# A change to a kernel

A Trainium2 kernel in Tile. Each change is traced through the code before it is run; then its result is given, and at the end why.

## The inputs

From the reference program:

~~~python
D_MODEL = 1024
BATCH = 1
SEQ = 2048
DEPTH = 1
D_MIX = D_MODEL
HG_WIDTH = D_MIX // 2
HG_HEAD_DIM = 128
HG_HEADS = HG_WIDTH // HG_HEAD_DIM
HG_CHUNK = 64
SW_WIDTH = D_MIX - HG_WIDTH
SW_HEAD_DIM = 64
SW_Q_HEADS = SW_WIDTH // SW_HEAD_DIM
SW_KV_HEADS = SW_Q_HEADS // 4
SW_KV_WIDTH = SW_KV_HEADS * SW_HEAD_DIM
WINDOW = 128
ROPE_THETA = 500000.0
ROPE_DIM = SW_HEAD_DIM // 4
DN_ALPHA = (2.0 * DEPTH) ** 0.25
DN_BETA = (8.0 * DEPTH) ** -0.25
LN_EPS = 1e-5
RMS_EPS = 1e-6
IN_SIZES = (HG_WIDTH, HG_WIDTH, HG_WIDTH, HG_WIDTH, SW_WIDTH, SW_KV_WIDTH, SW_KV_WIDTH, SW_WIDTH)
IN_WIDTH = sum(IN_SIZES)
IN_SPLITS = tuple(int(s) for s in np.cumsum(IN_SIZES)[:-1])
_first_inputs = first_inputs
_narrow_inputs = first_inputs
DEPTH_2 = 2
MIX_WIDTH = D_MODEL
BRANCH = MIX_WIDTH // 2
GLA_HEADS = 4
GLA_DK = BRANCH // 2 // GLA_HEADS
GLA_DV = BRANCH // GLA_HEADS
GLA_RANK = 16
GLA_TAU = 16.0
GLA_CHUNK = 64
SGU_GROUPS = 4
SGU_CHUNK = 128
RET_HEADS = 4
CHUNK = 64
def setup_inputs(seed=0):
    out = dict(first_inputs(seed))
    for name, value in second_inputs(seed + 1).items():
        if name != "x":
            out[name + "_2"] = value
    for name, value in third_inputs(seed + 2).items():
        if name != "x":
            out[name + "_3"] = value
    return out
def setup_inputs(seed=0):
    import zlib
    import numpy as np
    out = dict(_drawn_inputs(seed))
    spreads = {}
    factors = {'sinks': 2.676, 'l0_b_a_2': 3.179, 'l0_sgu_ln_b_2': 6.712, 'ml_b_i_3': 8.0}
    for name, (base, spread) in spreads.items():
        noise = np.random.default_rng([zlib.crc32(name.encode()), seed]).standard_normal(out[name].shape)
        drawn = base * np.exp(spread * noise) if base else spread * noise
        out[name] = __import__('jax').numpy.asarray(drawn.astype(out[name].dtype))
    for name, factor in factors.items():
        out[name] = (out[name] * factor).astype(out[name].dtype)
    return out
~~~

## The kernel

This version passes the check below. Parts that the changes do not touch are left out, as marked.

~~~python
from contextlib import ExitStack
import numpy as np
import concourse.bass as bass
import concourse.tile as tile
from concourse import mybir
from concourse._compat import with_exitstack
from concourse.masks import make_identity
F32 = mybir.dt.float32
F32R = mybir.dt.float32r
I32 = mybir.dt.int32
U8 = mybir.dt.uint8
BF16 = mybir.dt.bfloat16
AF = mybir.ActivationFunctionType
ALU = mybir.AluOpType
AX = mybir.AxisListType
PSUM = bass.MemoryType.PSUM
D = 1024
T = 2048
TB = 512
NB = T // TB
NEGB = -1e30
ALPHA1 = float(2.0 ** 0.25)
ALPHA2 = float(4.0 ** 0.25)
RS3 = float(0.375 ** 0.5)
def _r(a, b):
    return np.arange(a, b)
_RET_PERM = np.concatenate([_r(0, 16), _r(32, 48), _r(16, 32), _r(48, 64)])
def _retperm(base):
    return [np.concatenate([base + (2 * g + i) * 64 + _RET_PERM for i in range(2)]) for g in range(2)]
def _grp(base, n):
    return [_r(base + 128 * g, base + 128 * g + 128) for g in range(n)]
# ... lines 32 to 47 left out
def chunks_per_tile(n):
    return 8 if n == 128 else (4 if n == 256 else 2)
def pack_in(w, layer):
    w = np.asarray(w, dtype=np.float32)
    out = []
    for mode, cols in plan(layer):
        s = w[:, cols]
        n = len(cols)
        per = chunks_per_tile(n)
        s = s.reshape(8 // per, per, 128, n).transpose(0, 2, 1, 3).reshape(8 // per, 128, per * n)
        out.append(np.concatenate([s, np.zeros((8 // per, 128, 1024 - per * n), np.float32)], axis=2))
    return np.ascontiguousarray(np.concatenate(out, axis=0))
ORDER = {1: (4, 5, 6, 7, 0, 1, 2, 3), 2: (4, 5, 6, 7, 0, 1, 2, 3), 3: (4, 5, 6, 7, 0, 1, 2, 3), 4: (0, 1, 6, 7, 2, 3, 4, 5)}
def pack_out(w, layer):
    w = np.asarray(w, dtype=np.float32)
    w = w.reshape(8, 128, D)[list(ORDER[layer])]
    s = w.reshape(4, 2, 128, 2, 512).transpose(3, 0, 2, 1, 4).reshape(8, 128, 1024)
    return np.ascontiguousarray(s)
def _const_tables():
# ... lines 67 to 72 left out
    C = np.ones((128, T), f32)
    S = np.zeros((128, T), f32)
# ... lines 75 to 82 left out
    band = np.where((j > tq) & (j <= tq + 128), 0.0, NEGB).astype(f32)
# ... lines 84 to 109 left out
COLS = {}
# ... lines 111 to 116 left out
NCOL = _n
# ... lines 118 to 131 left out
    def put(name, a):
        o, w = COLS[name]
        a = np.asarray(a)
        cols[:a.shape[0], o:o + w] = a.reshape(a.shape[0], w)
# ... lines 136 to 175 left out
    bias = np.where(valid[:, None, :], g["att_rel_bias_3"][0][:, idx].transpose(1, 0, 2), np.float32(NEGB)).astype(f32)
# ... lines 177 to 185 left out
class Build:
    def __init__(self, ctx, tc, I, O, layers=(1, 2, 3, 4), nblk=NB):
        self.tc, self.nc, self.I, self.O = tc, tc.nc, I, O
        self.layers, self.nblk = layers, nblk
        pool = lambda name, bufs, **k: ctx.enter_context(tc.tile_pool(name=name, bufs=bufs, **k))
# ... lines 191 to 201 left out
    def const(self, shape, dt, name):
        return self.c1.tile(shape, dt, tag=name, name=name)
    def u(self, shape=(128, 512), dt=F32):
        return self.up.tile(list(shape), dt, tag="u", name="u")
    def t(self, shape=(128, 512), dt=F32):
        return self.tp.tile(list(shape), dt, tag="t", name="t")
    def g(self, shape=(128, 512)):
        return self.tp.tile(list(shape), F32, tag="g", name="g", bufs=2)
    def hp(self):
        return self.tc.high_priority(offset=2500)
    def later(self, n):
        return self.tc.high_priority(offset=-n)
    def tb(self):
        return self.tp.tile([128, 544], F32, tag="tb", name="tb", bufs=3)
    def pw(self):
        return self.tp.tile([128, 640], F32, tag="pw", name="pw", bufs=3)
    def big(self, i, shape, dt):
        return self.bp.tile(shape, dt, tag=f"big{i}", name="big")
    def s(self, n, tag):
        for w, bufs in ((8, 40), (16, 6), (24, 4), (32, 4), (64, 2)):
            if n <= w:
                return self.sp.tile([128, n], F32, tag=f"s{w}", name=tag, bufs=bufs)
    def acc(self):
        return self.ps_a.tile([128, 512], F32, tag="acc", name="acc")
    def mm(self):
        return self.ps_m.tile([128, 512], F32, tag="mm", name="mm")
    def col(self, name, i=0, n=1, p0=0, p1=128):
        o, w = COLS[name]
        return self.cols[p0:p1, o + i:o + i + n]
    def act(self, out, in_, f, scale=1.0, bias=0.0, accum=None):
        if isinstance(bias, float) and bias != 0.0:
            bias = self.cbias(bias)[:in_.shape[0]]
        if accum is None:
            return self.nc.scalar.activation(out, in_, f, bias=bias, scale=scale)
        return self.nc.scalar.activation(out, in_, f, bias=bias, scale=scale, accum_out=accum)
    def cbias(self, v):
        if v not in self.cb:
            t = self.const([128, 1], F32, f"cb{len(self.cb)}")
            self.nc.vector.memset(t, v)
            self.cb[v] = t
        return self.cb[v]
    def stt(self, out, in0, s, in1, op0, op1):
        return self.nc.vector.scalar_tensor_tensor(out, in0, s, in1, op0, op1)
    def tt(self, out, a, b, op, eng=None):
        return (eng or self.nc.vector).tensor_tensor(out, a, b, op)
    def ts(self, out, a, s1, s2, op0, op1=None, eng=None):
        eng = eng or self.nc.vector
        if op1 is None:
            return eng.tensor_scalar(out, a, s1, None, op0)
        return eng.tensor_scalar(out, a, s1, s2, op0, op1)
    def mmul(self, out, lhsT, rhs, start=True, stop=True):
        return self.nc.tensor.matmul(out, lhsT, rhs, start=start, stop=stop)
    def tr(self, out, in_):
        return self.nc.tensor.transpose(out, in_, self.ident)
    def rstd(self, y, v):
        q = self.s(v.shape[1], "nq")
        self.ts(y.bitcast(I32), v.bitcast(I32), -0.5, 1597463007.0, ALU.mult, ALU.add)
        self.stt(q, y, -0.5, y, ALU.mult, ALU.mult)
        self.tt(q, q, v, ALU.mult)
        self.stt(y, q, 1.5, y, ALU.add, ALU.mult)
        self.stt(q, y, RS3, y, ALU.mult, ALU.mult)
        self.tt(q, q, v, ALU.mult)
        self.stt(q, q, -1.25 / RS3, q, ALU.add, ALU.mult)
        self.stt(y, q, 1.875, y, ALU.add, ALU.mult)
# ... lines 266 to 297 left out
        self.kv = None
# ... lines 299 to 301 left out
        e0, e1, mx = self.s(4, "e0"), self.s(4, "e1"), self.s(4, "e2")
# ... lines 303 to 323 left out
        self.nsk = self.const([128, 8], F32, "nsk")
# ... lines 325 to 351 left out
    def weight(self, src, n=1024, eng=None):
        nc = self.nc
        with self.hp():
            st = self.wst.tile([128, n], F32, tag="wst", name="wst")
            nc.sync.dma_start(st, src[:, 0:n])
            hi = self.whl.tile([128, n], F32R, tag="whi", name="whi")
            lo = self.whl.tile([128, n], F32R, tag="wlo", name="wlo")
            nc.scalar.copy(hi, st)
            self.tt(lo, st, hi.bitcast(F32), ALU.subtract, eng)
        return hi, lo
    def next_w(self, n=1024, eng=None):
        w = self.weight(self.wi[self.wpos], n, eng)
        self.wpos += 1
        return w
    def group(self, ps, w, a, b):
        hi, lo = [x.rearrange("p (k c) -> p k c", k=8) for x in w]
        for k in range(8):
            self.mmul(ps[:, a:b], hi[:, k], self.ah[:, k, a:b], start=(k == 0), stop=False)
            self.mmul(ps[:, a:b], hi[:, k], self.al[:, k, a:b], start=False, stop=False)
            self.mmul(ps[:, a:b], lo[:, k], self.ah[:, k, a:b], start=False, stop=(k == 7))
    def in_b(self):
        ps = self.acc()
        self.group(ps, self.next_w(), 0, TB)
        return ps
    def in_b4(self):
        ps, ws = [], []
        for g in range(4):
            ps.append(self.acc())
            ws.append(self.next_w())
            self.group(ps[g], ws[g], 0, 256)
            if g < 2:
                self.flush()
        for g in range(4):
            self.group(ps[g], ws[g], 256, 512)
        self.flush()
        return ps
    def flush(self):
        if self.pending:
            self.pending.pop(0)()
    def in_a(self, n=512, hook=None):
        per = chunks_per_tile(n)
        acc = [self.acc() for _ in range(4)]
        for j in range(8 // per):
# ... lines 395 to 397 left out
            for t in range(4):
                c = slice(t * 128, t * 128 + 128)
                for i in range(per):
                    k = j * per + i
                    self.mmul(acc[t][:, 0:n], self.ah[:, k, c], hi[:, i], start=(k == 0), stop=False)
                    self.mmul(acc[t][:, 0:n], self.ah[:, k, c], lo[:, i], start=False, stop=False)
                    self.mmul(acc[t][:, 0:n], self.al[:, k, c], hi[:, i], start=False, stop=(k == 7))
            if hook:
                hook(j)
        return acc
    def gate(self, ps, out, half=0.5):
        with self.hp():
            self.act(out, ps, AF.Tanh, scale=half)
            self.stt(out, out, 1.0, ps, ALU.add, ALU.mult)
    def load_x(self, b):
        nc = self.nc
        for t in range(4):
            c = slice(t * 128, t * 128 + 128)
            for i in range(2):
                st = self.u()
                nc.sync.dma_start(st, self.I["xt"][b, t, :, i * 512:i * 512 + 512])
                h = self.ah[:, 4 * i:4 * i + 4, c]
                nc.scalar.copy(h, c4(st))
                self.tt(self.al[:, 4 * i:4 * i + 4, c], c4(st), h.bitcast(F32), ALU.subtract)
    def load_xr(self, b):
        self.xr = self.big(b % 2, [128, 4, D], F32)
        for t in range(4):
            self.nc.sync.dma_start(self.xr[:, t], self.I["xr"][b, t])
    def split_mix(self, p, views, scale):
        nc = self.nc
        ps = self.mm()
        for t in range(4):
            self.tr(ps[:, t * 128:t * 128 + 128], views[t])
        self.act(self.ah[:, p], ps, AF.Copy, scale=scale)
        self.stt(self.al[:, p], ps, scale, self.ah[:, p].bitcast(F32), ALU.mult, ALU.subtract)
    def split_ch(self, p, k):
        m = self.mix[:, (k - 4) * 1024 + 512:(k - 4) * 1024 + 1024]
        self.nc.scalar.copy(self.ah[:, p], m)
        self.tt(self.al[:, p], m, self.ah[:, p].bitcast(F32), ALU.subtract, self.nc.gpsimd)
    def mixv(self, t, k):
        return self.mix[:, t * 1024 + k * 128:t * 1024 + k * 128 + 128]
    def out_proj(self, layer, b, split):
# ... lines 440 to 443 left out
        if layer < 4:
            lng, lnb = [self.u() for _ in range(2)], [self.u() for _ in range(2)]
            for i in range(2):
                nc.sync.dma_start(lng[i], self.I["lnp"][2 * layer - 2:2 * layer - 1, i * 512:i * 512 + 512].partition_broadcast(128))
                nc.sync.dma_start(lnb[i], self.I["lnp"][2 * layer - 1:2 * layer, i * 512:i * 512 + 512].partition_broadcast(128))
        acc = [self.acc() for _ in range(4)]
        for j in range(4):
            hi, lo = self.weight(wo[j])
# ... lines 452 to 455 left out
            for i in range(2):
                for t in range(4):
                    self.out_mm(acc[t], t, 2 * j + i, hi[:, i], lo[:, i])
        sts = []
        for t in range(4):
            x = self.xr[:, t, 0:512]
            self.stt(x, x, alpha, acc[t], ALU.mult, ALU.add)
            if layer < 4:
                st = self.s(12, "bst")
                nc.vector.bn_stats(st[:, 0:6], x)
                sts.append(st)
        ws = []
        acc = [self.acc() for _ in range(4)]
        for j in range(4):
            hi, lo = self.weight(wo[4 + j])
            ws.append((hi.rearrange("p (k c) -> p k c", k=2), lo.rearrange("p (k c) -> p k c", k=2)))
            if j == 0:
                for i in range(2):
                    for t in range(4):
                        self.out_mm(acc[t], t, i, ws[0][0][:, i], ws[0][1][:, i])
        for t in range(4):
            for k in range(2, 8):
                hi, lo = ws[k // 2]
                self.out_mm(acc[t], t, k, hi[:, k % 2], lo[:, k % 2])
                if k == 4 and t > 1 and not last:
                    if t == 2:
# ... lines 482 to 484 left out
            x = self.xr[:, t, 512:1024]
            self.stt(x, x, alpha, acc[t], ALU.mult, ALU.add)
            if layer == 4:
                nc.sync.dma_start(self.O[b * TB + t * 128:b * TB + t * 128 + 128, :], self.xr[:, t])
# ... lines 489 to 495 left out
            if not last and t % 2 == 0:
                nm = self.s(1, "nm")
                self.stt(nm, mv[:, 0:1], -1.0, y, ALU.mult, ALU.mult)
                self.act(x, x, AF.Identity, scale=y, bias=nm)
                continue
            for i in range(2):
# ... lines 502 to 506 left out
        if not last:
            self.pending = [lambda: self.split_x(layer, 2, lng, lnb), lambda: self.split_done(layer, 3)]
            if layer == 3:
                self.pending.append(self.rms_row)
    def rms_row(self):
        ss = self.s(8, "ss8")
        for t in range(4):
            for i in range(2):
                sq = self.t()
                self.act(sq, self.xr[:, t, i * 512:i * 512 + 512], AF.Square, accum=ss[:, 4 * i + t:4 * i + t + 1])
        v = self.s(4, "v4")
        self.tt(v, ss[:, 0:4], ss[:, 4:8], ALU.add)
        self.ts(v, v, 1.0 / D, 1e-6, ALU.mult, ALU.add)
        self.rstd(self.rs[:, 0:4], v)
        self.rms_cols()
    def rms_cols(self):
        self.ts(self.rs[:, 4:8], self.rs[:, 0:4], 0.5, None, ALU.mult)
        self.tt(self.rs[:, 8:12], self.rs[:, 0:4], self.rs[:, 0:4], ALU.mult)
        ps = self.mm()
        for t in range(4):
            self.mmul(ps[:, t * 128:t * 128 + 128], self.rs[:, t:t + 1].to_broadcast([128, 128]), self.ident)
        self.RS = self.u()
        self.nc.scalar.copy(self.RS, ps)
# ... lines 530 to 543 left out
    def split_x(self, layer, t, lng, lnb):
        x = self.xr[:, t]
        c = slice(t * 128, t * 128 + 128)
        for j in range(2):
            ps = self.mm()
            for i in range(4):
                k = 4 * j + i
                self.tr(ps[:, i * 128:i * 128 + 128], x[:, k * 128:k * 128 + 128])
            f = self.t()
            for i in range(4):
                k = 8 * (layer - 1) + 4 * j + i
                o = slice(i * 128, i * 128 + 128)
                self.act(f[:, o], ps[:, o], AF.Identity, scale=self.lgn[:, k:k + 1], bias=self.lbn[:, k:k + 1])
            h = self.ah[:, 4 * j:4 * j + 4, c]
            self.nc.vector.tensor_copy(h, c4(f))
# ... lines 559 to 563 left out
    def split_done(self, layer, t):
        x = self.xr[:, t]
        c = slice(t * 128, t * 128 + 128)
        for j in range(2):
            ps = self.mm()
            for i in range(4):
                k = 4 * j + i
                self.tr(ps[:, i * 128:i * 128 + 128], x[:, k * 128:k * 128 + 128])
            h, l = self.ah[:, 4 * j:4 * j + 4, c], self.al[:, 4 * j:4 * j + 4, c]
            if layer < 3:
# ... lines 574 to 581 left out
    def out_mm(self, ps, t, k, hi, lo):
        c = slice(t * 128, t * 128 + 128)
        self.mmul(ps, self.ah[:, k, c], hi, start=(k == 0), stop=False)
        self.mmul(ps, self.ah[:, k, c], lo, start=False, stop=False)
        self.mmul(ps, self.al[:, k, c], hi, start=False, stop=(k == 7))
    def lconst(self, layer, b):
        n = {1: 1280, 2: 1792, 3: 1024, 4: 1920}[layer]
        t = self.lp.tile([128, 1920], F32, tag="lc", name="lc")
        src = self.I[f"lc{layer}"]
        if layer == 1:
            src = src[b]
        self.nc.sync.dma_start(t[:, 0:n], src)
        return t
# ... lines 595 to 603 left out
        self.act(eN, eP, AF.Exp, scale=-scale)
        self.act(eP, eP, AF.Exp, scale=scale)
        em = self.s(12, "em")
        self.act(em, sm, AF.Exp, scale=scale)
        return eP, eN, em
    def masked(self, ps):
        am = self.am[self.am_i]
        self.am_i ^= 1
        self.nc.vector.copy_predicated(c4(am), self.cmask.unsqueeze(1).to_broadcast([128, 4, 128]), c4(ps))
        return am
    def trans4(self, src):
        ps = self.mm()
        for t in range(4):
            self.tr(ps[:, t * 128:t * 128 + 128], src[:, t * 128:t * 128 + 128])
        out = self.t()
        self.nc.scalar.copy(out, ps)
        return out
    def rms_to_mix(self, ps, h, eps):
        ss = self.s(4, "ss")
        for t in range(4):
            self.act(self.mixv(t, h), ps[:, t * 128:t * 128 + 128], AF.Square, accum=ss[:, t:t + 1])
        v = self.s(4, "v4")
        self.ts(v, ss, 1.0 / 128, eps, ALU.mult, ALU.add)
        y = self.s(4, "y4")
        self.rstd(y, v)
        dst = self.mix.rearrange("p (t c) -> p t c", t=4)[:, :, h * 128:h * 128 + 128]
        self.tt(dst, c4(ps), y.unsqueeze(2).to_broadcast([128, 4, 128]), ALU.mult)
    def gate_mix(self, accs, c0, n=512, half=None):
        for t in range(4):
            g = self.g((128, n))
            self.gate(accs[t][:, 0:n], g, 0.5 if half is None else half[:, t:t + 1])
            m = self.mix[:, t * 1024 + c0:t * 1024 + c0 + n]
            self.tt(m, m, g, ALU.mult, self.nc.gpsimd)
    def v_from(self, accs, scale=None):
        with self.hp():
            for t in range(4):
                if scale is None:
                    self.nc.scalar.copy(self.vb[:, t, :, 0:128], c4(accs[t]))
                else:
                    self.act(self.vb[:, t, :, 0:128], c4(accs[t]), AF.Copy, scale=scale[:, t:t + 1])
    def rope1(self, ps, out, C, S):
        sh = self.t()
        with self.hp():
            self.nc.vector.stream_shuffle(sh, ps, [i + 8 if i < 8 else (i - 8 if i < 16 else i) for i in range(32)])
            self.tt(out, ps, C, ALU.mult)
        self.tt(sh, sh, S, ALU.mult)
        self.tt(out, out, sh, ALU.add)
    def layer1(self, b, lc):
        nc = self.nc
        C, S, band = lc[:, 0:512], lc[:, 512:1024], lc[:, 1024:1280]
        first = self.in_b4()
        kt = self.t()
        self.rope1(first[0], kt, C, S)
        xs = self.big(b % 2, [128, 8, TB], F32R)
        K = []
        for kv in range(2):
            kh, kl = xs[:, 2 * kv], xs[:, 2 * kv + 1]
            self.stack_k(kt, kv, kh, kl)
            K.append((kh, kl))
        if b > 0:
            kp = xs[:, 4:8, 384:512]
            for kv in range(2):
                self.stack_k(self.kpv, kv, kp[:, kv], kp[:, 2 + kv])
            K = [(kh, kl, kp[:, kv], kp[:, 2 + kv]) for kv, (kh, kl) in enumerate(K)]
        nc.gpsimd.tensor_copy(self.kpv, kt[:, 384:512])
        vc = self.t()
        with self.hp():
            nc.scalar.copy(vc, first[1])
        ps = self.mm()
        for t in range(4):
            self.tr(ps[:, t * 128:t * 128 + 128], vc[:, t * 128:t * 128 + 128])
        V = xs[:, 4:8, 0:384]
        self.stack_v(c4(ps), V)
        V = [V[:, t] for t in range(4)]
        if b > 0:
            vp = self.u(dt=F32R)[:, 0:384]
            self.stack_v(self.vpv.unsqueeze(1), vp.unsqueeze(1))
            V.append(vp)
        nc.vector.tensor_copy(self.vpv, ps[:, 384:512])
        swa = self.swa(b, 0, [self.stack_q(first[2 + g], C, S) for g in range(2)], K[0], V, band)
        sg = self.mix.rearrange("p (t c) -> p t c", t=4)[:, :, 0:512]
        fs = [sg[:, :, h * 128:h * 128 + 128] for h in range(4)]
        for h in range(4):
            ps = self.in_b()
            with self.hp():
                self.act(fs[h], c4(ps), AF.Sigmoid)
                self.ts(fs[h], fs[h], self.oml[:, h:h + 1], self.lb[:, h:h + 1], ALU.mult, ALU.add)
            if h:
                next(swa)
        qs = []
        for g in range(2):
            qs.append(self.stack_q(self.in_b(), C, S))
            next(swa)
        swa = self.swa(b, 1, qs, K[1], V, band)
        self.v_from(self.in_a(hook=lambda j: next(swa) if j else None))
        kds = []
        for h in range(4):
            kd = self.u()
            self.ts(c4(kd), fs[h], -1.0, 1.0, ALU.mult, ALU.add)
            kds.append(kd)
        self.act(sg, sg, AF.Ln)
        qs = []
        for h in range(4):
            s = self.u()
            self.gate(self.in_b(), s)
            qs.append(s)
            if h < 2:
                next(swa)
        self.load_xr(b)
        for h in range(4):
            self.hgrn_head(h, kds[h], fs[h], qs[h])
        for c in range(4):
            g = self.g()
            self.gate(self.in_b(), g)
            m = self.mix[:, c * 1024 + 512:c * 1024 + 1024]
            self.tt(m, m, g, ALU.mult, nc.gpsimd)
        def split(p):
            k = ORDER[1][p]
            if k < 4:
                self.split_mix(p, [self.mixv(t, k) for t in range(4)], self.half["hgw"][:, k:k + 1])
            else:
                self.split_ch(p, k)
        split, hook = self.early(split)
        self.gate_mix(self.in_a(hook=hook), 0)
        return split
    def early(self, split):
        done = set()
        def once(p):
            if p not in done:
                done.add(p)
                split(p)
        def hook(j):
            if j in (1, 2):
                once(2 * j - 2)
                once(2 * j - 1)
        return once, hook
    def stack_k(self, k, kv, kh, kl):
        src = k[64 * kv:64 * kv + 64]
        for r in (slice(0, 64), slice(64, 128)):
            self.nc.scalar.copy(kh[r], src)
        for r in (slice(0, 64), slice(64, 128)):
            self.tt(kl[r], src, kh[64 * kv:64 * kv + 64].bitcast(F32), ALU.subtract)
    def stack_v(self, src, V):
        for kv in range(2):
            v = V[:, :, 192 * kv:192 * kv + 192].rearrange("p t (w d) -> p t w d", w=3)
            x = src[:, :, 64 * kv:64 * kv + 64]
            self.act(v[:, :, 0:3:2], x.unsqueeze(2).to_broadcast([128, V.shape[1], 2, 64]), AF.Copy, scale=0.5)
            self.stt(v[:, :, 1], x, 0.5, v[:, :, 0].bitcast(F32), ALU.mult, ALU.subtract)
    def stack_q(self, ps, C, S):
        q = self.t()
        self.rope1(ps, q, C, S)
        out = []
        for i in range(2):
            r, o = slice(64 * i, 64 * i + 64), slice(64 - 64 * i, 128 - 64 * i)
            x = self.u(dt=F32R)
            self.nc.scalar.copy(x[r], q[r])
            self.tt(x[o], q[r], x[r].bitcast(F32), ALU.subtract)
            out.append((x, r))
        return out
    def swa(self, b, kv, qs, K, V, band):
        heads = qs[0] + qs[1]
        nxt = self.swa_scores(b, 0, kv, heads, K, band)
        yield
        for t in range(4):
            cur = nxt
            if t < 3:
                nxt = self.swa_scores(b, t + 1, kv, heads, K, band)
            self.swa_out(b, t, kv, cur, V)
            yield
    def swa_scores(self, b, t, kv, heads, K, band):
        nc = self.nc
        off = 128 if b == 0 and t == 0 else 0
        c = slice(t * 128, t * 128 + 128)
        nm, den = self.s(4, "nm"), self.s(4, "den")
        pm = []
        for i in range(2):
            ps = self.mm()
            p = self.t()
            for j in range(2):
                x, r = heads[2 * i + j]
                o = 256 * j
                parts = [(o, K[0][:, (t - 1) * 128:(t + 1) * 128], K[1][:, (t - 1) * 128:(t + 1) * 128])] if t else [(o + 128, K[0][:, 0:128], K[1][:, 0:128])]
                if t == 0 and b > 0:
                    parts.append((o, K[2], K[3]))
                for o1, kh, kl in parts:
                    dst = ps[:, o1:o1 + kh.shape[1]]
                    self.mmul(dst, x[:, c], kh, start=True, stop=False)
                    self.mmul(dst, x[r, c], kl[r], start=False, stop=True)
                h = 4 * kv + 2 * i + j
                nc.vector.tensor_tensor_reduce(out=p[:, o + off:o + 256], in0=ps[:, o + off:o + 256], in1=band[:, off:256], scale=-0.125,
                                               scalar=self.nsk[:, h:h + 1], op0=ALU.add, op1=ALU.min, accum_out=nm[:, 2 * i + j:2 * i + j + 1])
            pm.append(p)
        es = self.s(4, "es")
        self.tt(es, self.col("sinks", 4 * kv, 4), nm, ALU.add)
        self.act(es, es, AF.Exp)
        for j in range(4):
            o = 256 * (j % 2)
            p = pm[j // 2][:, o + off:o + 256]
            self.act(p, p, AF.Exp, scale=-1.0, bias=nm[:, j:j + 1], accum=den[:, j:j + 1])
        self.tt(den, den, es, ALU.add)
        nc.vector.reciprocal(den, den)
        for j in range(4):
            o = 256 * (j % 2)
            p = pm[j // 2][:, o + off:o + 256]
            self.act(p, p, AF.Copy, scale=den[:, j:j + 1])
        return pm
    def swa_out(self, b, t, kv, pm, V):
        nc = self.nc
        kks = [1] if b == 0 and t == 0 else [0, 1]
        pT = {}
        for kk in kks:
            ps = self.mm()
            for n, j in enumerate((0, 2, 1, 3)):
                o = 256 * (j % 2) + 128 * kk
                self.tr(ps[:, n * 128:n * 128 + 128], pm[j // 2][:, o:o + 128])
            hi, lo = self.u(dt=F32R), self.u(dt=F32R)
            nc.scalar.copy(hi, ps)
            self.tt(lo, ps, hi.bitcast(F32), ALU.subtract)
            pT[kk] = hi, lo
        ps = self.mm()
        for i in range(2):
            o = 256 * i
            for kk in kks:
                v = V[t if kk else t - 1][:, 192 * kv + 64 * i:192 * kv + 64 * i + 128]
                for n in range(2):
                    self.mmul(ps[:, o:o + 256], v, pT[kk][n][:, o:o + 256], start=(kk == kks[0] and n == 0), stop=(kk == 1 and n == 1))
        m = self.mix.rearrange("p (c w) -> p c w", c=4)[:, 2 * kv:2 * kv + 2, 512 + 128 * t:640 + 128 * t]
        for i in range(2):
            r, o = slice(64 * i, 64 * i + 64), slice(64 - 64 * i, 128 - 64 * i)
            pv = ps[:, 256 * i:256 * i + 256].rearrange("p (c w) -> p c w", c=2)
            nc.scalar.copy(m[r], pv[o])
            self.tt(m[r], m[r], pv[r], ALU.add)
    def hgrn_head(self, h, kd, lf, qs):
        nc = self.nc
        G = self.t()
        for t in range(4):
# ... lines 840 to 843 left out
        ps = self.mm()
# ... lines 845 to 858 left out
        S = self.S1[:, h]
# ... lines 860 to 879 left out
    def layer2(self, b, lc):
# ... lines 881 to 884 left out
        def proj(ps):
            x = self.u()
            with self.hp():
                nc.scalar.copy(x, ps)
            qk.append(x)
        for ps in self.in_b4():
            proj(ps)
        lrt = self.s(64, "lrt").rearrange("p (t r) -> p t r", t=4)
        for t, ps in enumerate(self.in_a(272)):
# ... lines 894 to 896 left out
        ps = self.mm()
        for t in range(4):
            self.tr(ps[0:16, t * 128:t * 128 + 128], lrt[:, t])
        alr = self.t((96, 512), F32R)
        wa = self.t((96, 256), F32R)
# ... lines 902 to 909 left out
        for g in range(2):
            ps = self.mm()
            self.mmul(ps, wa[:, g * 128:g * 128 + 128], alr)
            ba = self.col("b_a", g)
            self.act(x4[:, g], ps, AF.Abs, bias=ba)
            self.ts(x4[:, 2 + g], ps, ba, 0.0, ALU.add, ALU.min)
        self.act(x4[:, 0:2], x4[:, 0:2], AF.Exp, scale=-1.0)
        self.act(x4[:, 0:2], x4[:, 0:2], AF.Ln, bias=1.0)
        Gs = []
        for g in range(2):
            self.tt(x4[:, g], x4[:, 2 + g], x4[:, g], ALU.subtract)
            nc.vector.tensor_tensor_scan(x4[:, 2 + g], self.rst, x4[:, g], 0.0, ALU.mult, ALU.add)
            Gs.append(x4[:, 2 + g])
        ems = []
        for g in range(2):
            eP, eN, em = self.decays(Gs[g], 1.0 / 16)
            self.stt(qk[g], qk[g], 0.125, eP, ALU.mult, ALU.mult)
            self.tt(qk[2 + g], qk[2 + g], eN, ALU.mult, nc.gpsimd)
            ems.append(em)
        for t, ps in enumerate(self.in_a(256)):
            with self.hp():
# ... lines 931 to 934 left out
        for t, ps in enumerate(self.in_a()):
            s = self.u()
            with self.hp():
                self.act(s, ps, AF.Gelu_apprx_tanh)
            svs.append(s)
        us = []
        for t, ps in enumerate(self.in_a()):
            s = self.u()
            with self.hp():
                self.act(s, ps, AF.Gelu_apprx_tanh)
            us.append(s)
        sps = []
        mv, v, y = self.s(32, "mv32"), self.s(16, "v16"), self.s(16, "y16")
# ... lines 948 to 964 left out
        for t, ps in enumerate(self.in_a()):
# ... lines 966 to 976 left out
        def split(p):
            k = ORDER[2][p]
            sc = self.half["glag"][:, k:k + 1] if k < 4 else 0.5
            self.split_mix(p, [self.mixv(t, k) for t in range(4)], sc)
# ... lines 981 to 983 left out
    def pair_heads(self, g, qd, kd, S, em, finish, coef=None):
        ams = []
        for i in range(2):
            r = slice(64 * i, 64 * i + 64)
            ps = self.mm()
            for t in range(4):
                c = slice(t * 128, t * 128 + 128)
                self.mmul(ps[:, c], kd[r, c], qd[r, c])
            ams.append(self.masked(ps))
        kT = self.trans4(kd)
        inc = self.mm()
# ... lines 995 to 1014 left out
    def ret_tables(self, b):
# ... lines 1016 to 1027 left out
        for c in (c1, c2, c3):
            self.stt(ang, k, -c, ang, ALU.mult, ALU.add)
        self.ts(ang, ang, 3.1415925, -3.1415925, ALU.min, ALU.max)
        C, S = self.u(), self.u()
        self.act(C, ang, AF.Abs)
        self.act(C, C, AF.Sin, scale=-1.0, bias=float(np.pi / 2))
        self.act(S, ang, AF.Sin, scale=self.col("sgn"))
        return C, S
    def layer3(self, b, lc):
# ... lines 1037 to 1040 left out
        C, S = self.ret_tables(b)
        qk = []
        perm = [(i + 16) % 32 for i in range(32)]
        for i in range(4):
# ... lines 1045 to 1052 left out
            self.tt(c4(s), c4(s), gt[:, i // 2, i % 2].unsqueeze(1).to_broadcast([128, 4, 128]), ALU.mult)
            qk.append(s)
        self.v_from(self.in_a())
        for g in range(2):
            self.pair_heads(g, qk[g], qk[2 + g], self.S3[:, g], None, self.groupnorm_to_mix, coef=self.col("cg", g))
        pl = []
        for g in range(4):
# ... lines 1060 to 1066 left out
            for l in range(g + 1):
                d = 1 << l
                start = 16 - ((2 << g) - (2 << l))
                cur = self.tb()
                self.tt(cur[:, start:528], prev[:, start:528], prev[:, start - d:528 - d], ALU.add, nc.gpsimd if l == 0 else None)
                prev = cur
            w = 2 << g
            out = self.u()
            self.stt(out, prev[:, 16:528], 1.0 / w, pb[:, 16:528], ALU.mult, ALU.subtract)
            if b == 0:
                e = self.s(16, "e16")
                self.tt(e, prev[:, 16:32], self.col("cinv", 16 * g, 16), ALU.mult)
                self.tt(out[:, 0:16], e, pb[:, 16:32], ALU.subtract)
            pl.append(out)
        for g in range(4):
            gd = self.g()
# ... lines 1083 to 1086 left out
        def split(p):
            k = ORDER[3][p]
            if k < 4:
                self.split_mix(p, [self.mixv(t, k) for t in range(4)], self.half["retg"][:, k:k + 1])
            else:
                self.split_ch(p, k)
# ... lines 1093 to 1109 left out
    def layer4(self, b, lc):
# ... lines 1111 to 1141 left out
        for t, ps in enumerate(self.in_a(264)):
# ... lines 1143 to 1146 left out
        ps = self.mm()
        for t in range(4):
            self.tr(ps[0:36, t * 128:t * 128 + 128], self.ift[:, t])
        gps = ps
        xd = self.dp.tile([4, 128, D], F32, tag="xd", name="xd")
# ... lines 1152 to 1154 left out
        kv = self.kv = self.big(b % 2, [128, 8, TB], F32R)
# ... lines 1156 to 1158 left out
        for t, ps in enumerate(self.in_a()):
# ... lines 1160 to 1166 left out
            self.ts(sst, sst, rs2[:, t:t + 1], 64e-6, ALU.mult, ALU.add)
            qks.append(qk)
        def qk_out(j):
            if j != 1:
# ... lines 1171 to 1178 left out
            for g in range(4):
                ps2 = self.mm()
                for t in range(4):
                    self.tr(ps2[:, t * 128:t * 128 + 128], qks[t][:, g * 128:g * 128 + 128])
                for i in range(2):
                    r, o = slice(64 * i, 64 * i + 64), slice(64 - 64 * i, 128 - 64 * i)
# ... lines 1185 to 1193 left out
        for t, ps in enumerate(self.in_a(256, hook=qk_out)):
# ... lines 1195 to 1200 left out
        gt = self.ml_gates(gps)
        band = self.band(b, qh, ql, (old, kv), near, far)
        self.v_from(self.in_a(hook=lambda j: next(band)), rs)
        for h in range(4):
            q = self.conv4(h, self.in_b(), RS)
            next(band)
            k = self.conv4(4 + h, self.in_b(), RS)
            next(band)
            next(band)
            self.ml_head(h, q, k, gt)
        self.xr = self.big(1 - b % 2, [128, 4, D], F32)
# ... lines 1212 to 1225 left out
        for i2 in range(2):
            ps = self.mm()
            for t in (2 * i2, 2 * i2 + 1):
                for i in range(2):
                    o = (t % 2) * 256 + i * 128
                    self.tr(ps[:, o:o + 128], cv[i][:, t * 128:t * 128 + 128])
                st = self.s(6, "st6")
                lnp.append(ps[:, (t % 2) * 256:(t % 2) * 256 + 256])
                nc.vector.bn_stats(st, lnp[t])
                nc.vector.bn_aggr(mv[:, 2 * t:2 * t + 2], st)
# ... lines 1236 to 1248 left out
        for t in range(4):
            th = self.g() if t < 2 else self.t()
            with self.hp():
                self.act(th, accs[t], AF.Tanh, scale=hrs[:, t:t + 1])
            ths.append(th)
        ss = self.s(16, "ss16")
        for t in range(4):
# ... lines 1256 to 1266 left out
        def split(p):
            k = ORDER[4][p]
            if k < 2:
                m = self.bandv(k)
                nc.scalar.copy(halves(self.ah[:, p]), m)
                self.tt(halves(self.al[:, p]), m, halves(self.ah[:, p].bitcast(F32)), ALU.subtract, nc.gpsimd)
            else:
                self.split_mix(p, [self.mixv(t, k) for t in range(4)], self.half["mlg"][:, k - 2:k - 1] if k < 6 else 0.25)
        split, hook = self.early(split)
        self.gate_mix(self.in_a(hook=hook), 256, half=hrs)
        return split
    def bandv(self, c):
        return self.mix.rearrange("p (t w) -> p t w", t=4)[:, 2 * c:2 * c + 2, 0:256]
    def band(self, b, qh, ql, kv, near, far):
        units = [(h, tp) for h in range(4) for tp in range(2)]
        nxt = self.band_scores(b, *units[0], qh, ql, kv, near, far)
        for i, (h, tp) in enumerate(units):
            cur = nxt
            if i + 1 < len(units):
                nxt = self.band_scores(b, *units[i + 1], qh, ql, kv, near, far)
            yield
            self.band_out(b, h, tp, cur, kv)
            yield
    def band_scores(self, b, h, tp, qh, ql, kv, near, far):
        nc = self.nc
        r = slice(64 * (h % 2), 64 * (h % 2) + 64)
        shared = None
        probs = []
        for i in range(2):
            t = 2 * tp + i
            c = slice(t * 128, t * 128 + 128)
            w0 = max(0, 4 - t) * 128 if b == 0 else 0
            n0 = max(w0, 384)
            p = self.pw()
            m = self.s(3, "m3")
            mx = 3e38
            parts = [(n0, 640, near[:, h, n0 - 384:256], m[:, 0:1])]
            if w0 < 384:
                parts.append((w0, 384, far[:, w0:384], m[:, 1:2]))
            for a, e, bias, acc in parts:
                k0, k1 = t + a // 128, t + e // 128
                if k0 < 4 < k1:
                    left, right = max(4 - k0, 2), max(k1 - 4, 2)
                    ps = self.mm()
                    runs = [(0, 0, 4 - left, left), (left * 128, 1, 0, right)]
                    o = (left - (4 - k0)) * 128
                else:
                    if a >= 384:
                        shared = shared or (self.mm(), [0])
                        ps, o = shared[0], shared[1][0]
                        shared[1][0] += 256
                    else:
                        ps, o = self.mm(), 0
                    runs = [(o, k0 // 4, k0 % 4, k1 - k0)]
                for at, side, k, n in runs:
                    key = kv[side][:, h, k * 128:(k + n) * 128]
                    dst = ps[:, at:at + n * 128]
                    self.mmul(dst, qh[h][:, c], key, start=True, stop=False)
                    self.mmul(dst, ql[h // 2][r, c], key[r], start=False, stop=True)
                nc.vector.tensor_tensor_reduce(out=p[:, a:e], in0=ps[:, o:o + e - a], in1=bias, scale=-1.0, scalar=mx, op0=ALU.add, op1=ALU.min, accum_out=acc)
                mx = acc
            d = m[:, 2:3]
            self.act(p[:, w0:640], p[:, w0:640], AF.Exp, scale=-1.0, bias=mx, accum=d)
            nc.vector.reciprocal(d, d)
            self.act(p[:, w0:640], p[:, w0:640], AF.Copy, scale=d)
            probs.append(p)
        return probs
    def band_out(self, b, h, tp, probs, kv):
        nc = self.nc
        t0 = 2 * tp
        lo = 4 if b == 0 else t0 + 1
        both = list(range(lo, t0 + 5))
        one = ([] if b == 0 else [(t0, 0)]) + [(t0 + 5, 1)]
        val = lambda k: kv[k // 4][:, 4 + k % 4, h * 128:h * 128 + 128]
        blk = lambda k, i: probs[i][:, (k - t0 - i) * 128:(k - t0 - i) * 128 + 128]
        def turned(blocks):
            ps = self.mm()
            for n, (k, i) in enumerate(blocks):
                self.tr(ps[:, n * 128:n * 128 + 128], blk(k, i))
            return ps[:, 0:128 * len(blocks)]
        full = []
        for a in range(0, len(both), 2):
            ks = both[a:a + 2]
            ps = turned([(k, i) for k in ks for i in range(2)])
            hi, lw = [self.t((128, ps.shape[1]), F32R) for _ in range(2)]
            nc.scalar.copy(hi, ps)
            self.tt(lw, ps, hi.bitcast(F32), ALU.subtract)
            full += [(val(k), x[:, n * 256:n * 256 + 256]) for n, k in enumerate(ks) for x in (hi, lw)]
            if a == 0:
                ps = turned(one)
                e = self.t((128, ps.shape[1]))
                nc.scalar.copy(e, ps)
        o = self.mm()
        for n, (v, x) in enumerate(full):
            self.mmul(o[:, 0:256], v, x, start=(n == 0), stop=(n == len(full) - 1))
            if n == 0:
                for j, (k, i) in enumerate(one):
                    self.mmul(o[:, i * 128:i * 128 + 128], val(k).bitcast(F32), e[:, j * 128:j * 128 + 128], start=False, stop=False)
        r, q = slice(64 * (h % 2), 64 * (h % 2) + 64), slice(64 - 64 * (h % 2), 128 - 64 * (h % 2))
        m = self.mix[:, (2 * (h // 2) + tp) * 1024:(2 * (h // 2) + tp) * 1024 + 256]
        nc.scalar.copy(m[r], o[q, 0:256])
        self.tt(m[r], m[r], o[r, 0:256], ALU.add)
# ... lines 1369 to 1381 left out
        self.act(th, o, AF.Tanh, scale=0.5)
        self.stt(o, th, 1.0, o, ALU.add, ALU.mult)
        return o
    def ml_gates(self, ps):
        nc = self.nc
        ip, lf, az = self.t((4, 512)), self.t((4, 512)), self.t((4, 512))
        bi, bf = self.col("bif", 0, 1, 0, 4), self.col("bif", 0, 1, 32, 36)
        self.act(ip, ps[0:4], AF.Identity, bias=bi)
        self.act(az, ps[32:36], AF.Abs, bias=bf)
        self.ts(lf, ps[32:36], bf, 0.0, ALU.add, ALU.min)
        self.act(az, az, AF.Exp, scale=-1.0)
        self.act(az, az, AF.Ln, bias=1.0)
        self.tt(lf, lf, az, ALU.subtract)
        bc, m = self.t((4, 512)), self.t((4, 512))
# ... lines 1396 to 1401 left out
        R = self.t()
        nc.gpsimd.memset(R, 0.0)
        bcast = lambda a: a.unsqueeze(2).to_broadcast([4, 4, 128])
        M = az
# ... lines 1406 to 1423 left out
        ps = self.mm()
# ... lines 1425 to 1427 left out
        ps = self.mm()
        for t in range(4):
            self.tr(ps[:, t * 128:t * 128 + 128], R[:, t * 128:t * 128 + 128])
        tok = self.s(64, "tok")
        nc.vector.tensor_copy(tok.rearrange("p (t k h) -> p t k h", t=4, k=4), ps.rearrange("p (t k w) -> p t k w", t=4, k=4)[:, :, :, 0:4])
# ... lines 1433 to 1435 left out
    def ml_head(self, h, q, k, gt):
# ... lines 1437 to 1439 left out
        ps = self.mm()
        self.mmul(ps, self.sel[:, h:h + 1].to_broadcast([64, 128]), nM)
        D = self.t()
        self.tt(c4(D), c4(ps), self.amask.unsqueeze(1).to_broadcast([128, 4, 128]), ALU.add)
        for t in range(4):
            c = slice(t * 128, t * 128 + 128)
            self.act(D[:, c], D[:, c], AF.Exp, bias=tok[:, t, 0, h:h + 1])
        ps = self.mm()
        for t in range(4):
# ... lines 1449 to 1451 left out
        ps = self.mm()
        for t in range(4):
            self.tr(ps[:, t * 128:t * 128 + 128], k[:, t * 128:t * 128 + 128])
        kw = self.t()
        self.stt(c4(kw), c4(ps), 2.0 * kc, tok[:, :, 2, h:h + 1].to_broadcast([128, 4, 128]), ALU.mult, ALU.mult)
# ... lines 1457 to 1482 left out
    def run(self):
        self.setup()
        for b in range(self.nblk):
            self.load_x(b)
            if 1 not in self.layers:
                self.load_xr(b)
            for l in self.layers:
                self.wi = self.I[f"wi{l}"]
                self.wpos = 0
                lc = self.lconst(l, b)
                split = {1: self.layer1, 2: self.layer2, 3: self.layer3, 4: self.layer4}[l](b, lc)
                self.out_proj(l, b, split)
def halves(ap):
    return ap.rearrange("p (a b) -> p a b", a=2)
def c4(ap):
    return ap.rearrange("p (a b) -> p a b", a=4)
@with_exitstack
def tile_kernel(ctx: ExitStack, tc: tile.TileContext, I, O, layers=(1, 2, 3, 4), nblk=NB):
    Build(ctx, tc, I, O, layers, nblk).run()
def kernel(**inputs):
# ... lines 1503 to 1506 left out
    feeds, I = {}, {}
    for name, a in arrays.items():
        feeds[f"in_{name}_dram"] = a
        I[name] = nc.dram_tensor(f"in_{name}_dram", a.shape, mybir.dt.from_np(a.dtype), kind="ExternalInput").ap()
    O = nc.dram_tensor("out_0_dram", (T, D), F32, kind="ExternalOutput").ap()
# ... lines 1512 to 1516 left out
~~~

## The check

Each version is built for the chip and then run in the instruction-level simulator with its race detector on. The run must end, and the outputs must be finite and agree with the reference within bounds. A version can fail by a data race, a semaphore race, a deadlock, NaN or inf, wrong values, a read of memory that it has not written, or a refusal by the build. The simulator fills memory that was never written with NaN and refuses most reads of bytes that still belong to an earlier tile. Tile gives a tile its slot at its first write; tiles of one tag take their slots in the order in which the code first writes them, while other ready work may be reordered; a deadlock over slots is found when the kernel is built.

## Change 1, to the kernel above

~~~diff
--- before.py
+++ after.py
@@ -789,6 +789,8 @@
                     dst = ps[:, o1:o1 + kh.shape[1]]
                     self.mmul(dst, x[:, c], kh, start=True, stop=False)
                     self.mmul(dst, x[r, c], kl[r], start=False, stop=True)
+            for j in range(2):
+                o = 256 * j
                 h = 4 * kv + 2 * i + j
                 nc.vector.tensor_tensor_reduce(out=p[:, o + off:o + 256], in0=ps[:, o + off:o + 256], in1=band[:, off:256], scale=-0.125,
                                                scalar=self.nsk[:, h:h + 1], op0=ALU.add, op1=ALU.min, accum_out=nm[:, 2 * i + j:2 * i + j + 1])
@@ -1291,7 +1293,7 @@
         nc = self.nc
         r = slice(64 * (h % 2), 64 * (h % 2) + 64)
         shared = None
-        probs = []
+        probs, todo = [], []
         for i in range(2):
             t = 2 * tp + i
             c = slice(t * 128, t * 128 + 128)
@@ -1299,7 +1301,6 @@
             n0 = max(w0, 384)
             p = self.pw()
             m = self.s(3, "m3")
-            mx = 3e38
             parts = [(n0, 640, near[:, h, n0 - 384:256], m[:, 0:1])]
             if w0 < 384:
                 parts.append((w0, 384, far[:, w0:384], m[:, 1:2]))
@@ -1323,14 +1324,17 @@
                     dst = ps[:, at:at + n * 128]
                     self.mmul(dst, qh[h][:, c], key, start=True, stop=False)
                     self.mmul(dst, ql[h // 2][r, c], key[r], start=False, stop=True)
-                nc.vector.tensor_tensor_reduce(out=p[:, a:e], in0=ps[:, o:o + e - a], in1=bias, scale=-1.0, scalar=mx, op0=ALU.add, op1=ALU.min, accum_out=acc)
-                mx = acc
-            d = m[:, 2:3]
+                todo.append((p, m, a, e, ps[:, o:o + e - a], bias, acc))
+            probs.append((p, m, w0))
+        for p, m, a, e, ps, bias, acc in todo:
+            mx = 3e38 if a >= 384 else m[:, 0:1]
+            nc.vector.tensor_tensor_reduce(out=p[:, a:e], in0=ps, in1=bias, scale=-1.0, scalar=mx, op0=ALU.add, op1=ALU.min, accum_out=acc)
+        for p, m, w0 in probs:
+            d, mx = m[:, 2:3], m[:, 1:2] if w0 < 384 else m[:, 0:1]
             self.act(p[:, w0:640], p[:, w0:640], AF.Exp, scale=-1.0, bias=mx, accum=d)
             nc.vector.reciprocal(d, d)
             self.act(p[:, w0:640], p[:, w0:640], AF.Copy, scale=d)
-            probs.append(p)
-        return probs
+        return [p for p, m, w0 in probs]
     def band_out(self, b, h, tp, probs, kv):
         nc = self.nc
         t0 = 2 * tp
~~~

### Trace

1. The diff, hunk by hunk.
 - `swa_scores`: the `j` loop is split. Both heads' matmuls into `ps` come first, then both `tensor_tensor_reduce`. It touches one `mm` bank per `i`, `p` (tag `t`) and `nm`.
 - `band_scores`: adds the list `todo`.
 - `band_scores`: drops the running `mx = 3e38`.
 - `band_scores`: the reduce becomes a `todo` entry. Reduces run after all matmuls of both `i`, then the exponentials. It touches tags `mm`, `pw` (3 slots) and `s8` (40 slots).

2. `swa_scores`, indices. First trip, b=0, t=0: `off` = 128. For j=0, `parts` is one entry at 128, writing `ps[:, 128:256]`; for j=1 it writes `ps[:, 384:512]`. The second loop sets `o = 256 * j` again and reads `ps[:, 128:256]` and `ps[:, 384:512]`. Middle trip, t=2: writes 0:256 and 256:512 and reads the same. For b>0, t=0 the two parts fill o+128..o+256, then o..o+128. Every byte read is written, and `h`, `nm` column and `p` range match the head. The leftover `x, r` of the first loop are unused in the second.

3. Does j=1's `start=True` damage j=0's unread scores? By the Trainium skill's PSUM page, such a matmul clears written-bits for the bank but not data. The j=0 group has ended, and nothing accumulates into its columns again. Its fp32 values stay readable.

4. Removing the reduce between heads also removes a cross-engine wait in that bank. From `stack_q`, j=0 has `r` = 0:64 and j=1 has `r` = 64:128. PE now receives for one bank: full 128 rows, rows 0..63, full 128 rows, rows 64..127 (t>0). Could the two 64-row tiles write the bank at once? The PSUM page warns that different row tiles may not access one bank at the same time, and queue order alone is not a general cure. Here `self.mmul(dst, x[:, c], kh, start=True, stop=False)` of j=1 stands between them. It uses all row groups, including those of j=0's tile and of j=1's own, so the two half-height matmuls are not neighbours with disjoint rows. The TensorE page states matmuls start and end in program order. The adjacent pairs are always full against half, which share rows. At b>0, t=0, the passing order full, half, full, half within one head already has that half-to-full adjacency without a reduce between. The new pair separated by a full matmul is the most delicate access of this hunk; the printed order keeps the two apart.

5. PE against Vector in that bank: reduce j=0 reads after both heads' matmuls. Tile tracks bank-level dependencies between engines, so the reduce waits for the PE writes to the bank. The scheduler cannot leave an unordered pair.

6. `band_scores`, arithmetic. b=0, tp=0: t=0 gives w0=512, n0=512, one part (512, 640), k0=4, k1=5, shared columns 0:128. t=1 gives w0=384 and part (384, 640), shared columns 256:512. Both take `mx = 3e38` because a >= 384, and the exponential takes `m[:, 0:1]` since w0 is not below 384. b=0, tp=1, t=2: w0=256, near part plus far (256, 384); the far reduce takes `m[:, 0:1]` as scalar, written by the near reduce just before it in `todo`. The exponential then takes `m[:, 1:2]`. b>0: w0=0, far (0, 384), same chain. These are exactly the former values of `mx`.

7. Names: the `todo` tuple stores the slice `ps[:, o:o + e - a]` at append time, so later changes of `o` and `ps` do not alter it. `p`, `m`, `w0` are carried in tuples too. The return list holds two `p` tiles in order i=0, 1, as `band_out` expects in `probs[i]`.

8. PSUM slots. b>0, tp=0: t=0 near has k0=3, k1=5, a crossing, own bank M1; far k0=0, k1=3, bank M2. t=1 near is shared, M3; far k0=1, k1=4, M4. Four banks are traced before any reduce, where formerly reduces came between. tp=1: shared M1 for both near parts, M2 and M3 for the two crossing far parts. The `ps_m` depth is in lines left out. Must M4 wait for something that waits on M4? If M4 needs M1's slot, M1's release needs only its reduce, which depends on M1's finished matmuls and on `p` of i=0. That reduce is ready and Vector order places it first in `todo`. No cycle arises from this wait.

9. `pw` has 3 slots, and `band` calls the next `band_scores` before `band_out(cur)`. Two old `p` plus new p0 fill the three; new p1 waits for a release by `band_out`'s transposes. At that point p0's two reduces have slots and can run, freeing M1 and M2 in tp=0. M3 and M4 stay held by p1's blocked reduces. Formerly, with p1 blocked, its near and far banks M3 and M4 were equally held, M1 and M2 equally free. In tp=1 the shared bank and M3 stay held in both orders. So `band_out`'s `turned` sees the same number of free banks. Its copies and subtractions depend on old `p` only, not on the blocked reduces. First writes of `pw` remain p0 then p1, of `s8` one `m` each in the same order.

10. Delayed exponentials: p0's `Exp`, `reciprocal` and `Copy` now trail p1's reduces. They are needed by the next unit's `band_out`, while p1's slot depends on the current unit's `p`, already complete. For unit 0, two slots of three suffice. The chain only points backwards.

11. Shared bank in `band_scores`: t=3's near matmuls with `start=True` write columns 256:512 while 0:256 awaits its reduce. Data survives as in step 3. Here `r` depends on `h` alone, so both `i` use one row tile and the step 4 question does not arise.

12. Weighing: indices, maxima, slots and banks come out equivalent. The riskiest new access is the pair of half-row matmuls of two heads in one bank in `swa_scores`, closed by the full-height `self.mmul(dst, x[:, c], kh, start=True, stop=False)` between them. A deadlock over `mm` with `pw` is the second risk, closed by step 9. The forecast is a pass.

Verdict before the run: it passes the check (chance of passing: 79 in 100).

### Result

The version failed with a data race.

~~~text
PsumBankConflict: PSUM bank conflict (core 0): PE WRITE(mm_553) and the earlier PE WRITE(mm_553) both use PSUM bank 7, partitions 0-31, and nothing orders them: the earlier instruction is PE instruction #246 and engine PE is only synchronized with PE instructions through #220. PSUM collision: two Tensor Engine matmuls from different row tiles (stationary operands at SBUF partitions 0 and 64, tiling mode 64x128) write the same PSUM bank quadrant (partitions 0-127 and 0-127) without ordering. The PE array runs different row tiles of one tiling mode concurrently; on trn2 this is NRT error 1004 (PSUM_COLLISION) at 4 or more fp32 columns per matmul and silently wrong sums at 1-2 columns.
Prior Instruction I-556 :  PE Matmult out=[dt.float32@mm_553_set+128:[[512, 128], [1, 128]]] in=[dt.float32r@big_439_set+512:[[4096, 64], [1, 128]], dt.float32r@u_467_set:[[512, 64], [1, 128]]] start_tensor_calc=False stop_tensor_calc=True tile_size=(64, 128) tile_position=(0, 0) 
Current Instruction I-558 :  PE Matmult out=[dt.float32@mm_553_set+384:[[512, 128], [1, 128]]] in=[dt.float32r@big_439_set+262656:[[4096, 64], [1, 128]], dt.float32r@u_470_set+32768:[[512, 64], [1, 128]]] start_tensor_calc=False stop_tensor_calc=True tile_size=(64, 128) tile_position=(64, 0)  update:S[PE_49]+=4
~~~

## Trying a fix

The message names two PE writes of `mm_553` in bank 7: I-556, PE #246, at +128 from row tile (0, 0), and I-558 at +384 from (64, 0). They are the `kl[r]` matmuls of heads j=0 and j=1 at b=0, t=0, where `off` is 128. `stack_q` gives neighbouring heads opposite `r`, and `heads[2 * i + j]` pairs them in one bank. The added second `for j in range(2):` delays the first reduce, which had made PE wait. Step 4 saw this pair but took the full-height matmul between them for ordering; PE is only synchronized through #220. One bank must therefore hold heads of equal `r`: 0 with 2, 1 with 3. That keeps the batching; restoring the reduce between would undo it. In `band_scores`, `r` is fixed per call.

~~~diff
--- before.py
+++ after.py
@@ -781,5 +781,5 @@
             p = self.t()
             for j in range(2):
-                x, r = heads[2 * i + j]
+                x, r = heads[i + 2 * j]
                 o = 256 * j
                 parts = [(o, K[0][:, (t - 1) * 128:(t + 1) * 128], K[1][:, (t - 1) * 128:(t + 1) * 128])] if t else [(o + 128, K[0][:, 0:128], K[1][:, 0:128])]
@@ -792,7 +792,7 @@
             for j in range(2):
                 o = 256 * j
-                h = 4 * kv + 2 * i + j
+                h = 4 * kv + i + 2 * j
                 nc.vector.tensor_tensor_reduce(out=p[:, o + off:o + 256], in0=ps[:, o + off:o + 256], in1=band[:, off:256], scale=-0.125,
-                                               scalar=self.nsk[:, h:h + 1], op0=ALU.add, op1=ALU.min, accum_out=nm[:, 2 * i + j:2 * i + j + 1])
+                                               scalar=self.nsk[:, h:h + 1], op0=ALU.add, op1=ALU.min, accum_out=nm[:, i + 2 * j:i + 2 * j + 1])
             pm.append(p)
         es = self.s(4, "es")
@@ -800,12 +800,12 @@
         self.act(es, es, AF.Exp)
         for j in range(4):
-            o = 256 * (j % 2)
-            p = pm[j // 2][:, o + off:o + 256]
+            o = 256 * (j // 2)
+            p = pm[j % 2][:, o + off:o + 256]
             self.act(p, p, AF.Exp, scale=-1.0, bias=nm[:, j:j + 1], accum=den[:, j:j + 1])
         self.tt(den, den, es, ALU.add)
         nc.vector.reciprocal(den, den)
         for j in range(4):
-            o = 256 * (j % 2)
-            p = pm[j // 2][:, o + off:o + 256]
+            o = 256 * (j // 2)
+            p = pm[j % 2][:, o + off:o + 256]
             self.act(p, p, AF.Copy, scale=den[:, j:j + 1])
         return pm
@@ -817,6 +817,6 @@
             ps = self.mm()
             for n, j in enumerate((0, 2, 1, 3)):
-                o = 256 * (j % 2) + 128 * kk
-                self.tr(ps[:, n * 128:n * 128 + 128], pm[j // 2][:, o:o + 128])
+                o = 256 * (j // 2) + 128 * kk
+                self.tr(ps[:, n * 128:n * 128 + 128], pm[j % 2][:, o:o + 128])
             hi, lo = self.u(dt=F32R), self.u(dt=F32R)
             nc.scalar.copy(hi, ps)
~~~

Each score bank now receives half-height matmuls from one row tile only, so the reported pair lands in different banks. The mapping from head to tile and columns changes alike in the scores, both probability loops and `swa_out`; sinks, `nm` and `den` keep head order. Tile counts and first-write order stay. Full and half matmuls already adjoined in the passing kernel. A slot deadlock in `band_scores` would have stopped the build of change 1, whose `band_scores` hunks the patch keeps. Chance of passing: 88 in 100.

The patched version passed the check.

The run confirms that equal-`r` pairing passes the whole check; the version was not run on a chip. The patch cures the fault: each bank in `swa_scores` takes half-height matmuls from one row tile, and the reduces stay grouped, so no part of the change is given up. The `band_scores` hunks were not tested alone, so they are not proven singly. "One bank must therefore hold heads of equal `r`" is too strong: separate banks for the two heads would also keep the row tiles apart. The printed code shows no other place to mend.

## Why change 1 failed

The rule is in the message and in the Trainium skill's PSUM page: different row tiles may not write one PSUM bank at the same time, and software has to order them. Before the change, j=0's `tensor_tensor_reduce` waited for its matmuls, and j=1's matmuls waited for that read of the same bank. The runs do not settle whether the full-height matmul between would spare a chip.

The trace in hindsight. Step 4 went wrong. It found the right pair, then closed with "The new pair separated by a full matmul is the most delicate access of this hunk; the printed order keeps the two apart." That took a matmul in the queue for synchronization, although the same step had recorded that queue order is no general cure. The printed `r, o = slice(64 * i, 64 * i + 64), slice(64 - 64 * i, 128 - 64 * i)` and the removed wait on the reduce showed the fault beforehand.

The remark on b>0, t=0 is true but lends no support: there both half-height matmuls of one head have the same `r`. The restriction "(t>0)" was also too narrow, since the message's offsets 128 and 384 fit b=0, t=0.

Step 12 repeated the closure. Step 11's distinction holds: in `band_scores` `r` follows `h`, so its shared bank has one row tile. The second risk of step 12, a deadlock over `mm` with `pw`, did not appear in the patched version, which passed with the `band_scores` hunks in place.

To carry over. When a Vector or Scalar access to a PSUM bank is moved from between two matmul groups that write the bank, check whether they use different row tiles: that access may have been the only wait ordering them, and a full-height matmul between is not a wait to the checker.
